# Three sum-product row pairs instead of two in the second feed-forward matmul, with its own step orders and a third buffer for the left-hand sums

A Trainium2 kernel in Tile, reviewed for correctness before it was run.

## The reference

~~~python
import jax, jax.numpy as jnp
from jax import lax
import numpy as np
D_MODEL = 2048
BATCH = 1
SEQ = 256
DEPTH = 2
GRID_W = 64
HEAD_DIM = 128
NA_HEADS = D_MODEL // HEAD_DIM
NA_WIN_ROWS = 8
NA_WIN_COLS = 16
DIL_GROUPS = ((128, 1), (512, 4), (2048, 16))
DIL_HEADS = 8
ROPE_THETA = 500000.0
ROPE_DIM = HEAD_DIM // 4
D_FF = 4 * D_MODEL
N_MIXERS = 2
BLOCK_Q = 128
EPS = 1e-6
NEG = -1e30
kernel_name = "hybrid_natten_dilated_encoder"
def rms_norm(x, g):
    xf = x.astype(jnp.float32)
    y = xf * lax.rsqrt(jnp.mean(xf * xf, axis=-1, keepdims=True) + EPS)
    return (y * g.astype(jnp.float32)).astype(x.dtype)
def sq_relu_mlp(h, w1, w2):
    return jnp.square(jax.nn.relu(h @ w1)) @ w2
def neighbourhood_attention(h, w_qkv, rpb, w_o):
    B, T, _ = h.shape
    rows = T // GRID_W
    kh = min(NA_WIN_ROWS, rows)
    kw = NA_WIN_COLS
    qkv = (h @ w_qkv).reshape(B, rows, GRID_W, 3, NA_HEADS, HEAD_DIM)
    q = qkv[:, :, :, 0] * (HEAD_DIM ** -0.5)
    k = qkv[:, :, :, 1]
    v = qkv[:, :, :, 2]
    cols = np.arange(GRID_W)
    col_start = np.clip(cols - kw // 2, 0, GRID_W - kw)
    col_mask = (cols[None, :] >= col_start[:, None]) & (cols[None, :] < col_start[:, None] + kw)
    col_idx = np.clip(cols[None, :] - cols[:, None] + NA_WIN_COLS - 1, 0, 2 * NA_WIN_COLS - 2)
    rpb_cols = rpb[:, :, col_idx].transpose(0, 2, 1, 3)
    mask = jnp.asarray(col_mask)[:, None, :]
    def one_row(r):
        rs = jnp.clip(r - kh // 2, 0, rows - kh)
        q_r = lax.dynamic_index_in_dim(q, r, axis=1, keepdims=False)
        k_r = lax.dynamic_slice_in_dim(k, rs, kh, axis=1)
        v_r = lax.dynamic_slice_in_dim(v, rs, kh, axis=1)
        row_off = rs + jnp.arange(kh) - r
        bias = jnp.take(rpb_cols, row_off + NA_WIN_ROWS - 1, axis=2)
        s = jnp.einsum('bqhd,brwhd->bhqrw', q_r, k_r).astype(jnp.float32)
        s = s + bias.astype(jnp.float32)[None]
        s = jnp.where(mask, s, NEG)
        p = jax.nn.softmax(s, axis=(-2, -1))
        return jnp.einsum('bhqrw,brwhd->bqhd', p.astype(v.dtype), v_r)
    out = lax.map(one_row, jnp.arange(rows))
    out = out.transpose(1, 0, 2, 3, 4).reshape(B, T, NA_HEADS * HEAD_DIM)
    return out @ w_o
def apply_partial_rotary(x, cos, sin):
    half = ROPE_DIM // 2
    x1 = x[..., :half]
    x2 = x[..., half:ROPE_DIM]
    return jnp.concatenate([x1 * cos - x2 * sin, x2 * cos + x1 * sin, x[..., ROPE_DIM:]], axis=-1)
def banded_attention(q, k, v, half):
    L, hd = q.shape[-2], q.shape[-1]
    lead = q.shape[:-2]
    nl = len(lead)
    qb = min(BLOCK_Q, L)
    nb = -(-L // qb)
    pad = nb * qb - L
    qp = jnp.pad(q, [(0, 0)] * nl + [(0, pad), (0, 0)]).reshape(*lead, nb, qb, hd)
    kp = jnp.pad(k, [(0, 0)] * nl + [(half, half + pad), (0, 0)])
    vp = jnp.pad(v, [(0, 0)] * nl + [(half, half + pad), (0, 0)])
    idx = np.arange(nb)[:, None] * qb + np.arange(qb + 2 * half)[None, :]
    kb = jnp.take(kp, idx, axis=-2)
    vb = jnp.take(vp, idx, axis=-2)
    qpos = np.arange(nb)[:, None] * qb + np.arange(qb)[None, :]
    kpos = idx - half
    valid = ((np.abs(kpos[:, None, :] - qpos[:, :, None]) <= half)
             & (kpos[:, None, :] >= 0) & (kpos[:, None, :] < L))
    s = jnp.einsum('...nqd,...nkd->...nqk', qp, kb).astype(jnp.float32)
    s = jnp.where(jnp.asarray(valid), s, NEG)
    lse = jax.nn.logsumexp(s, axis=-1)
    p = jnp.exp(s - lse[..., None])
    o = jnp.einsum('...nqk,...nkd->...nqd', p.astype(v.dtype), vb)
    o = o.reshape(*lead, nb * qb, hd)[..., :L, :]
    lse = lse.reshape(*lead, nb * qb)[..., :L]
    return o, lse
def dilated_attention(h, w_qkv, w_o):
    B, T, _ = h.shape
    G = len(DIL_GROUPS)
    qkv = (h @ w_qkv).reshape(B, T, G, 3, DIL_HEADS, HEAD_DIM)
    pos = jnp.arange(T, dtype=jnp.float32)
    inv_freq = ROPE_THETA ** (-jnp.arange(0, ROPE_DIM, 2, dtype=jnp.float32) / ROPE_DIM)
    ang = pos[:, None] * inv_freq[None, :]
    cos = jnp.cos(ang)[:, None, :].astype(h.dtype)
    sin = jnp.sin(ang)[:, None, :].astype(h.dtype)
    outs, lses = [], []
    for g, (window, dil) in enumerate(DIL_GROUPS):
        L = T // dil
        n_side = (window // 2) // dil
        def split(t):
            return t.reshape(B, L, dil, DIL_HEADS, HEAD_DIM).transpose(0, 3, 2, 1, 4)
        q = apply_partial_rotary(qkv[:, :, g, 0], cos, sin) * (HEAD_DIM ** -0.5)
        k = apply_partial_rotary(qkv[:, :, g, 1], cos, sin)
        v = qkv[:, :, g, 2]
        o, lse = banded_attention(split(q), split(k), split(v), n_side)
        outs.append(o.transpose(0, 3, 2, 1, 4).reshape(B, T, DIL_HEADS, HEAD_DIM))
        lses.append(lse.transpose(0, 3, 2, 1).reshape(B, T, DIL_HEADS))
    wts = jax.nn.softmax(jnp.stack(lses, axis=0), axis=0)
    o = jnp.einsum('gbth,gbthd->bthd', wts.astype(h.dtype), jnp.stack(outs, axis=0))
    return o.reshape(B, T, DIL_HEADS * HEAD_DIM) @ w_o
def setup_inputs(seed: int = 0) -> dict:
    key = jax.random.key(seed)
    ks = jax.random.split(key, 16)
    f32 = jnp.float32
    G = len(DIL_GROUPS)
    def w(k, shape, fan_in):
        return jax.random.normal(k, shape, f32) * (fan_in ** -0.5)
    def gain(k):
        return 1.0 + 0.02 * jax.random.normal(k, (D_MODEL,), f32)
    return {
        "x": jax.random.normal(ks[0], (BATCH, SEQ, D_MODEL), f32),
        "na_norm": gain(ks[1]),
        "na_wqkv": w(ks[2], (D_MODEL, 3 * NA_HEADS * HEAD_DIM), D_MODEL),
        "na_rpb": 0.1 * jax.random.normal(ks[3], (NA_HEADS, 2 * NA_WIN_ROWS - 1, 2 * NA_WIN_COLS - 1), f32),
        "na_wo": w(ks[4], (NA_HEADS * HEAD_DIM, D_MODEL), NA_HEADS * HEAD_DIM),
        "ffn0_norm": gain(ks[5]),
        "ffn0_w1": w(ks[6], (D_MODEL, D_FF), D_MODEL),
        "ffn0_w2": w(ks[7], (D_FF, D_MODEL), D_FF),
        "dil_norm": gain(ks[8]),
        "dil_wqkv": w(ks[9], (D_MODEL, G * 3 * DIL_HEADS * HEAD_DIM), D_MODEL),
        "dil_wo": w(ks[10], (DIL_HEADS * HEAD_DIM, D_MODEL), DIL_HEADS * HEAD_DIM),
        "ffn1_norm": gain(ks[11]),
        "ffn1_w1": w(ks[12], (D_MODEL, D_FF), D_MODEL),
        "ffn1_w2": w(ks[13], (D_FF, D_MODEL), D_FF),
        "final_norm": gain(ks[14]),
    }
def reference(x, na_norm, na_wqkv, na_rpb, na_wo, ffn0_norm, ffn0_w1, ffn0_w2,
              dil_norm, dil_wqkv, dil_wo, ffn1_norm, ffn1_w1, ffn1_w2, final_norm):
    mixer_norms = (na_norm, dil_norm)
    ffns = ((ffn0_norm, ffn0_w1, ffn0_w2), (ffn1_norm, ffn1_w1, ffn1_w2))
    for i in range(DEPTH):
        m = i % N_MIXERS
        hn = rms_norm(x, mixer_norms[m])
        if m == 0:
            x = x + neighbourhood_attention(hn, na_wqkv, na_rpb, na_wo)
        else:
            x = x + dilated_attention(hn, dil_wqkv, dil_wo)
        g, w1, w2 = ffns[i]
        x = x + sq_relu_mlp(rms_norm(x, g), w1, w2)
    return rms_norm(x, final_norm)
_drawn_inputs = setup_inputs
def setup_inputs(seed=0):
    import zlib
    import numpy as np
    out = dict(_drawn_inputs(seed))
    spreads = {}
    factors = {'na_norm': 7.214,
     'na_rpb': 2.717,
     'ffn0_norm': 2.935,
     'dil_norm': 8.0,
     'ffn1_norm': 12.824,
     'final_norm': 7.816}
    for name, (base, spread) in spreads.items():
        noise = np.random.default_rng([zlib.crc32(name.encode()), seed]).standard_normal(out[name].shape)
        drawn = base * np.exp(spread * noise) if base else spread * noise
        out[name] = __import__('jax').numpy.asarray(drawn.astype(out[name].dtype))
    for name, factor in factors.items():
        out[name] = (out[name] * factor).astype(out[name].dtype)
    return out
~~~

## The kernel before

This version passed the check below.

Parts that the change does not touch are left out, as marked.

~~~python
from contextlib import ExitStack
import concourse.bass as bass
import concourse.tile as tile
from concourse import mybir
from concourse.masks import make_identity
from concourse._compat import with_exitstack
F32 = mybir.dt.float32
F32R = mybir.dt.float32r
AF = mybir.ActivationFunctionType
ALU = mybir.AluOpType
AX = mybir.AxisListType
P = 128
T = 256
D = 2048
KT = D // P
NB = D // 512
HD = 128
DFF = 8192
EPS = 1e-6
SCALE = HD ** -0.5
GRID_W = 64
ROWS = T // GRID_W
RPB = 15 * 31
# ... lines 24 to 34 left out
def tile_encoder(ctx: ExitStack, tc: tile.TileContext, ins, out):
    nc = tc.nc
    const = ctx.enter_context(tc.tile_pool(name="const", bufs=1))
    xpool = ctx.enter_context(tc.tile_pool(name="xpool", bufs=4))
    opool = ctx.enter_context(tc.tile_pool(name="opool", bufs=4))
    wpool = ctx.enter_context(tc.tile_pool(name="wpool", bufs=3))
    hlpool = ctx.enter_context(tc.tile_pool(name="hlpool", bufs=4))
    small = ctx.enter_context(tc.tile_pool(name="small", bufs=4))
    psum = ctx.enter_context(tc.tile_pool(name="psum", bufs=1, space=bass.MemoryType.PSUM))
    ctx.enter_context(tc.manual_schedule())
    x = const.tile([P, 2, D], F32, name="x")
    ident = const.tile([P, P], F32, name="ident")
    make_identity(nc, ident)
    warm = const.tile([P, 1], F32, name="warm")
    nc.vector.memset(warm, 1.0)
    nc.scalar.sqrt(warm, warm)
    gT = const.tile([P, 4, KT], F32, name="gT")
    namask = const.tile([P, GRID_W], F32, name="namask")
    banks = psum.tile([P, 8, 512], F32, name="banks")
    class Part:
        pool = guard = None
        def begin(self, name):
            self.end()
            self.name = name
            self.guard = tc.tile_pool(name=name, bufs=1, reuse_waits="tile")
            self.pool = self.guard.__enter__()
        def end(self):
            if self.guard is not None:
                self.guard.__exit__(None, None, None)
# ... lines 64 to 66 left out
    def scratch(shape, name):
        if part.name[0] == "f":
            return part.pool.tile(shape, F32, name=name, tag="t", bufs=2)
        return part.pool.tile(shape, F32, name=name, tag="p", bufs=5)
# ... lines 71 to 87 left out
    def load(i):
        if i >= len(steps):
            return
        s = steps[i]
        s.w = wpool.tile([P, 4, 512], F32, name="w", tag="w")
# ... lines 93 to 101 left out
    def two_parts(s, u):
        hi = hlpool.tile([P, 2, 512], F32R, name="wh", tag="wh")
        lo = hlpool.tile([P, 2, 512], F32R, name="wl", tag="wl")
        for a in range(2):
            s.hi[2 * u + a], s.lo[2 * u + a] = hi[:, a, :], lo[:, a, :]
        return hi, lo
    def prep(i, n):
        if i >= len(steps):
            return
        s = steps[i]
        if s.kind == "x":
            prep_x(s, n)
        elif n in (1, 3):
# ... lines 115 to 119 left out
            if i == 0:
                for a in range(2):
                    split(hi[:, a], lo[:, a], part[:, a])
            else:
                split(hi, lo, part)
    def prep_x(s, n):
        w = s.w
        if n == 0:
            t = s.sums = part.pool.tile([P, 4, 512], F32, name="sums", tag="sums", bufs=1)
# ... lines 129 to 131 left out
        elif n == 1:
            hi, lo = two_parts(s, 1)
            split(hi, lo, w[:, 2:4, :])
            s.hs = part.pool.tile([P, 4, 512], F32R, name="hs", tag="hs", bufs=2)
            nc.scalar.copy(s.hs, s.sums)
        elif n == 2:
            ls = part.pool.tile([P, 4, 512], F32R, name="ls", tag="ls", bufs=2)
            subtract(nc.vector, ls, s.sums, s.hs.bitcast(F32))
            for a in range(4):
                s.hi[4 + a], s.lo[4 + a] = s.hs[:, a, :], ls[:, a, :]
        else:
            hi, lo = two_parts(s, 0)
            split(hi[:, 1, :], lo[:, 1, :], w[:, 1, :])
    def block(w, k, c):
        return w[k, c // 512].rearrange("p (a n) -> p a n", n=512)
    def split(dst_hi, dst_lo, src):
        nc.scalar.copy(dst_hi, src)
# ... lines 149 to 153 left out
    def gemm_cols(w, col, xT, nk, done):
        acc = {}
        made = []
        for k in range(nk):
            def quarter(s, n, k=k):
                if k == 0:
# ... lines 160 to 163 left out
                    js, parts = range(n // 2 * 2, n // 2 * 2 + 2), range(n % 2 * 2, n % 2 * 2 + 2)
                else:
                    js, parts = range(4), (n,)
                for j in js:
                    o = acc[j // 2][:, j % 2, :]
                    cs = slice(j * P, (j + 1) * P)
                    for a in parts:
                        xt = xT[k][:, a]
                        first = k == 0 and a == 0
                        last = k == nk - 1 and a == 3
                        nc.tensor.matmul(o, s.hi[a][:, cs], xt.rearrange("p h t -> p (h t)"),
                                         start=first, stop=False)
                        nc.tensor.matmul(o[:, :T], s.lo[a][:, cs], xt[:, 0, :],
                                         start=False, stop=last)
            s = Step("a", [(block(w, k, col), 0, 4)], quarter)
            steps.append(s)
            made.append(s)
        for j in range(2):
            def ev(j=j):
                b = part.pool.tile([P, 2, T], F32, name="b", tag="b", bufs=2)
                nc.scalar.copy(b, acc[j][:, :, T:])
                z = part.pool.tile([P, 2, T], F32, name="z", tag="z", bufs=2)
# ... lines 186 to 188 left out
        made[-1].post.append(lambda: done([acc[("z", j)] for j in range(2)]))
        return made
    def products(o, s, xt, a, ts_, start, stop):
        xh, xl = xt[:, a, 0, ts_], xt[:, a, 1, ts_]
        three(o, (xh, xl), (s.hi[a], s.lo[a]), start, stop)
    def gemm_rows(w, col, xT, ks, acc, first_k, last_k):
        made = []
        for k in ks:
            def quarter(s, a, k=k):
                if k == first_k and a == 0:
                    pair = ps.acc()
                    for tb in range(2):
                        acc[tb] = pair[:, tb, :]
                for tb in range(2):
                    products(acc[tb], s, xT[k], a, slice(tb * P, (tb + 1) * P),
                             k == first_k and a == 0, k == last_k and a == 3)
            s = Step("a", [(block(w, k, col), 0, 4)], quarter)
            steps.append(s)
            made.append(s)
        return made
    def sum_banks():
        if ps.order is None:
            l = ps.pair
            a, b = (l + 1) % 3, (l + 2) % 3
            ps.order = [2 * a, 2 * a + 1, 2 * b, 2 * b + 1, 6, 7, 2 * l, 2 * l + 1]
        order, ps.order = ps.order, ps.order[4:] + ps.order[:4]
        ps.spare = order[4:]
        return {q: order[n] for n, q in enumerate(("2", "4", "S", "3", "1", "6", "7", "5"))}
    STD = {(0, 0): "2", (0, 1): "3", (1, 0): "4", (1, 1): "S"}
    def gemm_pair(w, cp, A, sums_of, order, finish, split_end=False):
        made, q = [], {}
        first_x = [n for n, o in enumerate(order) if o[0] == "x"]
        touched = set()
        def left(pair, which):
            t, u = A[pair // 2], 2 * (pair % 2)
            if which in ("S2", "S3", "S4"):
                c = sums_of[pair]
                return [c[:, h, ("S3", "S2", "S4").index(which), :] for h in range(2)]
            a, ts_ = {"A11": (0, 0), "A12": (1, 0), "S1": (0, 1), "A21": (0, 1), "A22": (1, 1)}[which]
            return [t[:, u + a, h, ts_ * P:(ts_ + 1) * P] for h in range(2)]
        def product(bank, a, b, last):
            if not q:
                q.update({k: banks[:, n, :] for k, n in sum_banks().items()})
            three(q[bank], a, b, bank not in touched, last)
            touched.add(bank)
        X = (("1", "A11", 2), ("2", "A12", 3), ("6", "S2", 6), ("7", "S3", 4), ("5", "S1", 5), ("4", "A22", 7),
             ("3", "S4", 1))
        for n, (kind, pair) in enumerate(order):
            k, u = pair // 2, pair % 2
            loads = [(w[k, 2 * cp + c].rearrange("p (a n) -> p a n", n=512)[:, 2 * u:2 * u + 2, :],
                      2 - 2 * c, 4 - 2 * c) for c in (1, 0)]
            if kind == "x":
                def quarter(s, m, pair=pair, n=n):
                    for bank, a, b in X[2 * m:2 * m + 2]:
                        product(bank, left(pair, a), (s.hi[b], s.lo[b]), n == first_x[-1] and bank in "1567")
            else:
                def quarter(s, m, pair=pair, n=n):
                    tb, c = ((0, 0), (1, 0), (1, 1), (0, 1))[m]
                    for kk in range(2):
                        b = 2 * (1 - c) + kk
                        a = (("A11", "A12"), ("A21", "A22"))[tb][kk]
                        product(STD[tb, c], left(pair, a), (s.hi[b], s.lo[b]), n == len(order) - 1 and kk == 1)
            s = Step(kind, loads, quarter)
            s.even = pair % 2 == 0
            steps.append(s)
            made.append(s)
        if split_end:
            ends = made[-2:]
            for e, s in enumerate(ends):
                def quarter(s, m, e=e):
                    tb, m = m // 2, m % 2
                    pair = order[len(order) - 2 + m][1]
                    for kk in range(2):
                        b = 2 * (1 - e) + kk
                        a = (("A11", "A12"), ("A21", "A22"))[tb][kk]
                        product(STD[tb, e], left(pair, a), (ends[m].hi[b], ends[m].lo[b]), m == 1 and kk == 1)
                s.quarters = quarter
        def begin(m):
            if m == 0:
                C = q["C"] = part.pool.tile([P, 4, 512], F32, name="C", tag="C")
# ... lines 269 to 273 left out
            elif m == 2:
                add(nc.vector, q["C"][:, 1, :], q["U"], q["5"])
            else:
                add(nc.vector, q["C"][:, 3, :], q["C"][:, 2, :], q["5"])
        def end(m):
            C = q["C"]
# ... lines 280 to 283 left out
            elif m == 2:
                add(nc.vector, C[:, 3, :], C[:, 3, :], q["S"])
            else:
                add(nc.vector, C[:, 1, :], C[:, 1, :], q["3"])
        s = made[first_x[-1] + 1]
        for m in range(4):
            s.after[m].append(lambda m=m: begin(m))
            if not split_end:
                made[-1].after[m].append(lambda m=m: end(m))
        finish(made, q)
        return made
    class Norm:
        def __init__(self, n, perm, pairs=()):
            self.n, self.perm = n, perm
            self.pairs, self.sums = pairs, {}
            self.xT = [None] * NB
            self.ss = small.tile([P, 2, NB], F32, name="ss", tag="ss", bufs=2)
        def squares(self, c):
# ... lines 302 to 311 left out
        def parts(self, c, half):
            if half == 0:
                self.xT[c] = xpool.tile([P, 4, 2, T], F32R, name="xT", tag="xT")
            xT = self.xT[c]
            if 2 * c + half in self.pairs:
                raw = scratch([P, 2, T], "gx")
# ... lines 318 to 320 left out
                self.sums[2 * c + half] = part.pool.tile([P, 2, 3, P], F32R, name="xs", tag="xs", bufs=len(self.pairs))
                sums_and_parts(raw, xT, half, self.sums[2 * c + half])
                return
            for which, a in [(which, 2 * half + a) for which in ("hi", "lo") for a in range(2)]:
                src = self.tp[:, a % 2, :]
                hi, lo = xT[:, a, 0, :], xT[:, a, 1, :]
                if self.perm:
                    src = src.rearrange("p (j s r) -> p r s j", s=4, r=4)
# ... lines 329 to 333 left out
                elif self.perm:
                    gx = scratch([P, T], "gx")
                    nc.vector.tensor_scalar(out=gx.rearrange("p (r s j) -> p r s j", s=4, r=4), in0=src,
                                            scalar1=g, scalar2=None, op0=ALU.mult)
                    nc.vector.tensor_tensor(out=xT[:, a, 1, :], in0=gx, in1=xT[:, a, 0, :].bitcast(F32),
                                            op=ALU.subtract)
                else:
                    nc.vector.scalar_tensor_tensor(out=lo, in0=src, scalar=g, in1=hi.bitcast(F32),
                                                   op0=ALU.mult, op1=ALU.subtract)
        def rstd(self):
            r = rsqrt_mean(self.ss)
            self.r = r
            self.rw = small.tile([P, 2, P], F32, name="rw", tag="rw", bufs=1)
# ... lines 347 to 352 left out
        def rows_out(self):
            self.bc = small.tile([P, T], F32, name="rbc", tag="rbc", bufs=1)
# ... lines 355 to 364 left out
        def cols_out(self):
            self.r = small.tile([P, 2], F32, name="rstd", tag="rstd", bufs=2)
            nc.vector.tensor_copy(self.r, self.r_ps[:, 0, 0:4].rearrange("p (t u) -> p t u", u=2)[:, :, 0])
    def sums_and_parts(raw, t, half, sums):
        c = scratch([P, 3, P], "c")
        a11, a21, a12, a22 = raw[:, 0, :P], raw[:, 0, P:], raw[:, 1, :P], raw[:, 1, P:]
# ... lines 371 to 375 left out
        nc.scalar.copy(hi, raw)
        nc.scalar.copy(sums[:, 0], c)
        subtract(nc.vector, lo, raw, hi.bitcast(F32))
        subtract(nc.vector, sums[:, 1], c, sums[:, 0].bitcast(F32))
    def rsqrt_mean(ss):
        a = small.tile([P, 2], F32, name="ms", tag="ms", bufs=2)
        nc.vector.tensor_reduce(out=a, in_=ss, op=ALU.add, axis=AX.X)
        nc.vector.tensor_scalar(out=a, in0=a, scalar1=1.0 / D, scalar2=EPS, op0=ALU.mult, op1=ALU.add)
        r = small.tile([P, 2], F32, name="rstd", tag="rstd", bufs=2)
        nc.scalar.sqrt(r, a)
        nc.vector.reciprocal(r, r)
        u = small.tile([P, 2], F32, name="ru", tag="ru", bufs=2)
# ... lines 388 to 390 left out
        nc.vector.tensor_tensor(out=r, in0=r, in1=u, op=ALU.mult)
        return r
    def add_rows(made, col_block, acc, norm, chunk_done):
        cs = slice(col_block * 512, (col_block + 1) * 512)
        for tb in range(2):
            made[-1].evac.append(lambda tb=tb: nc.vector.tensor_tensor(
                out=x[:, tb, cs], in0=x[:, tb, cs], in1=acc[tb], op=ALU.add))
        if norm is not None:
            made[-1].post.append(lambda: norm().squares(col_block))
        if chunk_done is not None:
            chunk_done(made[-1], col_block)
    later = []
# ... lines 403 to 412 left out
    def pending_norm(get, bc):
        def chunk_done(step, c, delay=0):
# ... lines 415 to 418 left out
            if c == NB - 1:
# ... lines 420 to 422 left out
                if get().perm:
                    at(i + 3, lambda: get().cols(), lambda: get().cols_out())
        return chunk_done
    norms = [Norm(0, False), None, None, None]
    n0 = norms[0]
    na_oT = [None] * 4
    rpb = ins["rpb"]
    def split_v(acc, r):
        hi = part.pool.tile([P, 2, 512], F32R, name="v", tag="mid", bufs=9)
        lo = part.pool.tile([P, 2, 512], F32R, name="v", tag="mid", bufs=9)
        for tb in range(2):
            nc.scalar.activation(hi[:, tb, :], acc[tb], AF.Copy, scale=r[:, tb:tb + 1])
        for tb in range(2):
            nc.vector.scalar_tensor_tensor(out=lo[:, tb, :], in0=acc[tb], scalar=r[:, tb:tb + 1],
                                           in1=hi[:, tb, :].bitcast(F32), op0=ALU.mult, op1=ALU.subtract)
        return hi, lo
    class NaHeads:
        def __init__(self, c):
            self.c = c
        def load_bias(self, h):
            if h == 0:
                pool, tag = ((opool, "o"), (part.pool, "bias"))[self.c % 2]
                self.bias = pool.tile([P, 4, 6, GRID_W], F32, name="bias", tag=tag)
            for e in range(2):
# ... lines 447 to 453 left out
        def qk(self, which):
            t = [part.pool.tile([P, 4, T], F32R, name="qk", tag="mid", bufs=9) for _ in range(2)]
            setattr(self, which, t)
            scale = SCALE if which == "q" else 1.0
            def done(zs):
                for z in zs:
# ... lines 460 to 462 left out
                for j, z in enumerate(zs):
                    split(t[0][:, 2 * j:2 * j + 2, :], t[1][:, 2 * j:2 * j + 2, :], z)
            return done
        def v_out(self, acc):
            self.v = split_v(acc, n0.r)
# ... lines 468 to 473 left out
        def s1_post(self, h):
            p = part.pool.tile([P, 2, T], F32, name="p", tag="p", bufs=5)
# ... lines 476 to 488 left out
        def s2_post(self, h):
            t = [part.pool.tile([P, 2, T], F32R, name="pT", tag="p", bufs=5) for _ in range(2)]
# ... lines 491 to 499 left out
        def s3_post(self, h):
            if na_oT[self.c] is None:
                na_oT[self.c] = opool.tile([P, 4, 2, T], F32R, name="oT", tag="o")
            t = na_oT[self.c]
            split(t[:, h, 0, :], t[:, h, 1, :], self.o[:, 0, :])
    def softmax(p):
        m = small.tile([P, 2], F32, name="m", tag="m")
        nc.vector.tensor_reduce(out=m, in_=p, op=ALU.max, axis=AX.X, negate=True)
        z = small.tile([P, 2], F32, name="sum", tag="sum")
        for tb in range(2):
            nc.scalar.activation(p[:, tb, :], p[:, tb, :], AF.Exp, bias=m[:, tb:tb + 1],
                                 accum_out=z[:, tb:tb + 1])
        nc.vector.reciprocal(z, z)
        for tb in range(2):
            nc.vector.tensor_scalar(out=p[:, tb, :], in0=p[:, tb, :], scalar1=z[:, tb:tb + 1], scalar2=None,
                                    op0=ALU.mult)
    wqkv = ins["na_wqkv"]
    NA_TASKS = ("s1", 0), ("s1", 1), ("s2", 0), ("s1", 2), ("s3", 0), ("s2", 1), ("s1", 3), ("s3", 1), \
        ("s2", 2), ("s3", 2), ("s2", 3), ("s3", 3)
    for c in range(4):
        H = NaHeads(c)
        H.done = {}
        for n, which in enumerate("qk"):
            made = gemm_cols(wqkv, n * D + c * 512, n0.xT, 4, lambda zs, H=H, which=which: H.done[which](zs))
            made[-1].evac.insert(0, lambda H=H, which=which: H.done.__setitem__(which, H.qk(which)))
        i = steps.index(made[0])
        for h in range(4):
            at(i + h, None, lambda H=H, h=h: H.load_bias(h))
        acc = {}
        made = gemm_rows(wqkv, 2 * D + c * 512, n0.xT, range(4), acc, 0, 3)
        made[-1].evac.append(lambda H=H, acc=acc: H.v_out(acc))
        i = steps.index(made[0])
        at(i, None, H.mask_bias)
        for n, (task, h) in enumerate(NA_TASKS):
            at(i + 1 + n, lambda H=H, h=h, task=task: getattr(H, task + "_pe")(h),
               lambda H=H, h=h, task=task: getattr(H, task + "_post")(h))
    def out_rows(w, xT, nk, norm, chunk_done, order):
        accs = [{} for _ in range(NB)]
        for c, k in order:
            made = gemm_rows(w, c * 512, xT, [k], accs[c], 0, nk - 1)
            if k == nk - 1:
                add_rows(made, c, accs[c], norm, chunk_done)
    def begin_norm(n, perm, pairs=()):
        norms[n] = Norm(n, perm, pairs)
        return pending_norm(lambda: norms[n], n == 2)
    FF_PAIRS = (3, 5)
    FF_ORDER = [("x" if k in FF_PAIRS else "s", k) for k in range(8)]
    FF_LAST = [FF_ORDER[k] for k in (0, 1, 3, 2, 5, 4, 6, 7)]
    parts = {len(steps) + 9: "feed-forward"}
    out_rows(ins["na_wo"], na_oT, 4, lambda: norms[1], begin_norm(1, False, FF_PAIRS),
             [(c, k) for c in range(3) for k in range(3)] + [(c, 3) for c in range(3)] + [(3, k) for k in range(4)])
    def ffn(norm, w1, w2, next_norm, next_done):
        for g in range(4):
            hT, sums = [None] * 4, {}
            def hidden(made, q, cp, hT=hT, sums=sums):
                i = steps.index(made[-1]) + 1
                def squared_relu(tb, n):
                    c = q["C"][:, 2 * tb + n, :]
                    nc.scalar.activation(c, c, AF.Relu, scale=norm.r[:, tb:tb + 1])
                    nc.scalar.activation(c, c, AF.Square)
                for m, (tb, n) in enumerate(((0, 0), (1, 0), (1, 1), (0, 1))):
                    at_after(i, m, lambda tb=tb, n=n: squared_relu(tb, n))
                for r in range(4):
                    held = {}
                    def pe(r=r, held=held):
                        held["t"] = t = ps.misc()
                        for a in range(2):
                            f = 2 * r + a
                            for tb in range(2):
                                nc.tensor.transpose(t[:, a, tb * P:(tb + 1) * P],
                                                    q["C"][:, 2 * tb + f // 4, f % 4 * P:(f % 4 + 1) * P], ident)
                    def post(r=r, held=held):
                        c, half, pair = 2 * cp + r // 2, r % 2, 4 * cp + r
                        if half == 0:
                            hT[c] = opool.tile([P, 4, 2, T], F32R, name="hT", tag="o")
                        if pair in FF_PAIRS:
                            raw = scratch([P, 2, T], "h")
                            nc.scalar.copy(raw, held["t"])
                            sums[pair] = part.pool.tile([P, 2, 3, P], F32R, name="hs", tag="hsum", bufs=len(FF_PAIRS))
                            sums_and_parts(raw, hT[c], half, sums[pair])
                        else:
                            to = hT[c][:, 2 * half:2 * half + 2]
                            split(to[:, :, 0, :], to[:, :, 1, :], held["t"])
                    at(i + 1 + r // 2, pe, post, quarter=r % 2 * 2)
            for cp in range(2):
                gemm_pair(w1, 2 * g + cp, norm.xT, norm.sums, FF_ORDER, lambda made, q, cp=cp: hidden(made, q, cp))
            w2g = w2[4 * g:4 * (g + 1)]
            last = g == 3
            def residual(made, q, cp):
                if last and next_norm() in fin and cp == 1:
                    def early():
                        add(nc.vector, x[:, 0, D // 2:], x[:, 0, D // 2:], both(q, 0))
                        subtract(nc.vector, x[:, 1, D // 2:D - 512], x[:, 1, D // 2:D - 512], q["C"][:, 2, :])
                        add(nc.vector, x[:, 1, D - 512:], x[:, 1, D - 512:], q["C"][:, 3, :])
                    made[-3].evac.append(early)
                    for tb in range(2):
                        made[-2].evac.append(lambda tb=tb: add(
                            nc.vector, x[:, tb, D // 2:D - 512], x[:, tb, D // 2:D - 512], q[STD[tb, 0]]))
                    made[-2].post.append(lambda: fin[0].squares(NB - 2))
                    made[-1].after[1].append(lambda: fin[0].finish(0, q["3"]))
                    made[-1].after[3].append(lambda: fin[0].finish(1, q["S"]))
                    return
                def rows(tb):
                    to = x[:, tb, cp * 1024:(cp + 1) * 1024]
                    add(nc.vector, to, to, both(q, tb))
                made[-1].evac.append(lambda: rows(1))
                made[-1].evac.append(lambda: rows(0))
                if last:
                    for c in (2 * cp, 2 * cp + 1):
                        made[-1].post.append(lambda c=c: next_norm().squares(c))
                        if next_done is not None:
                            next_done(made[-1], c, c % 2)
            def both(q, tb):
                return q["C"][:, 2 * tb:2 * tb + 2, :].rearrange("p a n -> p (a n)")
            for cp in range(2):
                end = last and next_norm() in fin and cp == 1
                gemm_pair(w2g, cp, hT, sums, FF_LAST if end else FF_ORDER,
                          lambda made, q, cp=cp: residual(made, q, cp), split_end=end)
    ffn(norms[1], ins["ffn0_w1"], ins["ffn0_w2"], lambda: norms[2], begin_norm(2, True))
    parts[len(steps)] = "attention"
    n2 = norms[2]
    dil_oT = [None] * 2
    rope = {}
    def load_rope():
        for name in ("rope_c", "rope_s"):
            rope[name] = part.pool.tile([32, T], F32, name=name)
            nc.scalar.dma_start(rope[name], ins[name])
    def make_rope():
        dm = part.pool.tile([P, 2, 512], F32, name="dmask", tag="mid", bufs=9)
        nc.scalar.dma_start(dm, ins["dmask"].rearrange("p (t k) -> p t k", t=2))
        rope["mask"] = dm
        for which, scale in (("q", SCALE), ("k", 1.0)):
            a = part.pool.tile([P, T], F32, name="ra", tag="ra" + which)
            b = part.pool.tile([32, T], F32, name="rb", tag="rb" + which)
            nc.vector.tensor_scalar(out=a, in0=n2.bc, scalar1=scale, scalar2=None, op0=ALU.mult)
            nc.vector.tensor_tensor(out=b, in0=a[:32], in1=rope["rope_s"], op=ALU.mult)
            nc.vector.tensor_tensor(out=a[:32], in0=a[:32], in1=rope["rope_c"], op=ALU.mult)
            rope[which] = (a, b)
    SWAP = [(i + 16) % 32 for i in range(32)]
    class DilHeads:
        def __init__(self, hh):
            self.hh = hh
            self.q, self.k, self.v, self.sc = {}, {}, {}, {}
        def qk(self, which, g):
            dt = F32R if g == 0 else F32
            t = [part.pool.tile([P, 4, T], dt, name="qk", tag="mid", bufs=9) for _ in range(2 if g == 0 else 1)]
            getattr(self, which)[g] = t
            a, b = rope[which]
            def turn(j, z):
                o = z if g == 0 else t[0][:, 2 * j:2 * j + 2, :]
                sh = part.pool.tile([32, 2, T], F32, name="sh", tag="p", bufs=5)
                nc.vector.stream_shuffle(sh, z[:32], SWAP)
                nc.vector.tensor_tensor(out=sh, in0=sh, in1=b.unsqueeze(1).to_broadcast([32, 2, T]), op=ALU.mult)
                nc.vector.tensor_tensor(out=o, in0=z, in1=a.unsqueeze(1).to_broadcast([P, 2, T]), op=ALU.mult)
                nc.vector.tensor_tensor(out=o[:32], in0=o[:32], in1=sh, op=ALU.add)
            def parts(j, z):
                if g == 0:
                    split(t[0][:, 2 * j:2 * j + 2, :], t[1][:, 2 * j:2 * j + 2, :], z)
            def done(zs):
                late.append(lambda: turn(0, zs[0]))
                late.append(lambda: [turn(1, zs[1]), parts(0, zs[0])])
                late.append(lambda: parts(1, zs[1]))
            return done
        def v_out(self, g, acc):
            if g == 0:
                self.v[g] = split_v(acc, n2.r)
                return
            t = part.pool.tile([P, 2, 512], F32, name="v", tag="mid", bufs=9)
            self.v[g] = t
            for tb in range(2):
                nc.scalar.activation(t[:, tb, :], acc[tb], AF.Copy, scale=n2.r[:, tb:tb + 1])
        def s1_pe(self, h, g):
            s = ps.misc()
            self.s = s
            n = T if g == 0 else P
            for tb in range(2):
                blk = slice(tb * P, (tb + 1) * P)
                keys = slice(0, T) if g == 0 else blk
                q, k = [t[:, h, blk] for t in self.q[g]], [t[:, h, keys] for t in self.k[g]]
                if g == 0:
                    three(s[:, tb, :], q, k, True, True)
                else:
                    nc.tensor.matmul(s[:, tb, :n], q[0], k[0], start=True, stop=True)
        def s1_post(self, h, g):
            if h % 2 == 0 and g == 0:
                self.sc[h // 2] = opool.tile([P, 2, 2, 512], F32, name="sc", tag="o")
            p = self.sc[h // 2][:, h % 2]
            ks = (slice(0, 256), slice(256, 384), slice(384, 512))[g]
            n = T if g == 0 else P
            nc.vector.tensor_tensor(out=p[:, :, ks], in0=self.s[:, :, :n], in1=rope["mask"][:, :, ks], op=ALU.add)
            if g == 2:
# ... lines 691 to 700 left out
        def s2_post(self, h):
            pT = part.pool.tile([P, 4, T], F32R, name="dpT", tag="mid", bufs=9)
            hi, lo = pT[:, 0:2, :], pT[:, 2:4, :]
            t = part.pool.tile([P, 2, T], F32, name="dpTd", tag="p", bufs=5)
# ... lines 705 to 707 left out
        def s3_pe(self, h):
            o = ps.misc()
            self.o = o
            hi, lo, pT = getattr(self, f"pT{h}")
            hs = slice(h * P, (h + 1) * P)
            for kt in range(2):
                three(o[:, 0, :], [v[:, kt, hs] for v in self.v[0]], [hi[:, kt, :], lo[:, kt, :]], kt == 0, False)
            for g in (1, 2):
                for tb in range(2):
                    blk = slice(tb * P, (tb + 1) * P)
                    nc.tensor.matmul(o[:, 0, blk], self.v[g][:, tb, hs], pT[:, g - 1, blk], start=False,
                                     stop=(g == 2 and tb == 1))
        def s3_post(self, h):
            if dil_oT[self.hh] is None:
                dil_oT[self.hh] = opool.tile([P, 4, 2, T], F32R, name="oT", tag="o")
# ... lines 723 to 728 left out
    wd = ins["dil_wqkv"]
    at(len(steps), None, load_rope)
    at(len(steps) + 2, None, make_rope)
    for hh in range(2):
        H = DilHeads(hh)
        H.done = {}
        begins = []
        for g in range(3):
            for n, which in enumerate("qk"):
                made = gemm_cols(wd, g * 3072 + n * 1024 + hh * 512, n2.xT, 4,
                                 lambda zs, H=H, which=which, g=g: H.done[which, g](zs))
                made[-1].evac.insert(0, lambda H=H, which=which, g=g: H.done.__setitem__((which, g), H.qk(which, g)))
            begins.append(steps.index(made[-1]) + 1)
        for g in range(3):
            acc = {}
            made = gemm_rows(wd, g * 3072 + 2048 + hh * 512, n2.xT, range(4), acc, 0, 3)
            made[-1].evac.append(lambda H=H, g=g, acc=acc: H.v_out(g, acc))
        for g in range(3):
            for h in range(4):
                at(begins[g] + 2 + h, lambda H=H, h=h, g=g: H.s1_pe(h, g), lambda H=H, h=h, g=g: H.s1_post(h, g))
        for h in range(4):
            at(begins[2] + 7 + h, lambda H=H, h=h: H.s2_pe(h), lambda H=H, h=h: H.s2_post(h))
            at(begins[2] + 12 + h // 2, lambda H=H, h=h: H.s3_pe(h), lambda H=H, h=h: H.s3_post(h),
               quarter=(1, 3)[h % 2])
    parts[len(steps) + 2] = "feed-forward"
    out_rows(ins["dil_wo"], dil_oT, 2, lambda: norms[3], begin_norm(3, False, FF_PAIRS),
             [(0, 0), (1, 0), (0, 1), (1, 1), (2, 0), (2, 1), (3, 0), (3, 1)])
    class Final:
        perm = False
        def __init__(self):
            self.ss = small.tile([P, 2, NB], F32, name="ss", tag="ss", bufs=2)
            self.part = small.tile([P, 2], F32, name="part", tag="part", bufs=1)
            self.o_v = out.rearrange("(t p) d -> p t d", p=P)
        def load(self):
            self.g = xpool.tile([P, D], F32, name="gf", tag="xT")
# ... lines 764 to 781 left out
        def finish(self, tb, acc):
# ... lines 783 to 785 left out
            ms = small.tile([P, 1], F32, name="fms", tag="fms", bufs=2)
            nc.vector.tensor_scalar(out=ms, in0=self.ss[:, tb, NB - 1:], scalar1=1.0 / D,
                                    scalar2=self.part[:, tb:tb + 1], op0=ALU.mult, op1=ALU.add)
            r = small.tile([P, 1], F32, name="fr", tag="fr", bufs=2)
            nc.scalar.sqrt(r, ms)
            nc.vector.reciprocal(r, r)
            u = small.tile([P, 1], F32, name="fu", tag="fu", bufs=2)
            nc.vector.scalar_tensor_tensor(out=u, in0=r, scalar=ms, in1=r, op0=ALU.mult, op1=ALU.mult)
            nc.vector.scalar_tensor_tensor(out=r, in0=u, scalar=-3.0, in1=r, op0=ALU.add, op1=ALU.mult)
            for c in range(NB):
# ... lines 796 to 799 left out
                elif c == NB - 1:
                    nc.vector.scalar_tensor_tensor(out=x[:, tb, cs], in0=x[:, tb, cs], scalar=r, in1=self.g[:, cs],
                                                   op0=ALU.mult, op1=ALU.mult)
                else:
                    nc.scalar.activation(x[:, tb, cs], x[:, tb, cs], AF.Copy, scale=r)
                nc.sync.dma_start(self.o_v[:, tb, cs], x[:, tb, cs])
    fin.append(Final())
    at(len(steps) + 113, None, fin[0].load)
    at(len(steps) + 117, None, fin[0].halve)
    ffn(norms[3], ins["ffn1_w1"], ins["ffn1_w2"], lambda: fin[0], None)
    for i, pe, post, q in later:
        if pe is None:
            steps[i].post.append(post)
        else:
            steps[i].tasks[q].append((pe, post))
    for i, n, f in later_after:
        steps[i].after[n].append(f)
    def load_x(begin, end):
        nc.sync.dma_start(x[:, :, begin:end], x_in[:, :, begin:end])
    nc.scalar.dma_start(gT, ins["gains"].rearrange("p (n k) -> p n k", k=KT))
    load(0)
# ... lines 821 to 842 left out
    for i, s in enumerate(steps):
# ... lines 844 to 848 left out
        for n in range(4):
# ... lines 850 to 852 left out
            for f in s.after[n]:
                f()
            if i == 0 and n in (1, 2):
                prep(1, 2 * n - 1)
            elif i in (1, 2):
                if n == 2:
                    prep(i + 2, 1)
            elif i and n < 3:
                prep(i + 2, n)
            for pe, post in s.tasks[n]:
# ... lines 863 to 873 left out
        run_late()
        if i < len(steps) - 2:
            s.w = s.hi = s.lo = s.hs = s.sums = s.pair = None
    part.end()
_WEIGHTS = ["na_wqkv", "na_wo", "ffn0_w1", "ffn0_w2", "dil_wqkv", "dil_wo", "ffn1_w1", "ffn1_w2"]
def _constants():
# ... lines 880 to 897 left out
    cos, sin = np.cos(ang).astype(np.float32), np.sin(ang).astype(np.float32)
    return {
        "namask": na,
        "dmask": dm,
# ... lines 902 to 904 left out
def kernel(**inputs):
# ... lines 906 to 921 left out
    ins = {
        name: nc.dram_tensor(f"in_{name}_dram", a.shape, mybir.dt.from_np(a.dtype), kind="ExternalInput").ap()
        for name, a in data.items()
    }
    out = nc.dram_tensor("out_0_dram", (T, D), F32, kind="ExternalOutput").ap()
    with tile.TileContext(nc) as tc:
        tile_encoder(tc, ins, out)
    r = run_bass_kernel_spmd(nc, [{f"in_{name}_dram": a for name, a in data.items()}], core_ids=[0])
    return r.results[0]["out_0_dram"].reshape(1, T, D)
~~~

## The change

The feed-forward matmuls run most contraction pairs directly and a few through a seven-product scheme, which needs fewer TensorE passes. This version keeps pairs 3 and 5 for the `w1` matmul and adds pair 6 for the `w2` matmul through `FF_PAIRS2`, with one more `hsum` buffer to hold its sums. `ff_order` builds the step list. Each `w2` call takes an order suited to its place: natural order where PSUM banks are still lent to transposes, an earlier start for the special pairs where they are not, and a separate order for the final call with the split end.

~~~diff
--- before.py
+++ after.py
@@ -541,11 +541,11 @@
                 add_rows(made, c, accs[c], norm, chunk_done)
     def begin_norm(n, perm, pairs=()):
         norms[n] = Norm(n, perm, pairs)
         return pending_norm(lambda: norms[n], n == 2)
-    FF_PAIRS = (3, 5)
-    FF_ORDER = [("x" if k in FF_PAIRS else "s", k) for k in range(8)]
-    FF_LAST = [FF_ORDER[k] for k in (0, 1, 3, 2, 5, 4, 6, 7)]
+    def ff_order(pairs, order=range(8)):
+        return [("x" if k in pairs else "s", k) for k in order]
+    FF_PAIRS, FF_PAIRS2 = (3, 5), (3, 5, 6)
     parts = {len(steps) + 9: "feed-forward"}
     out_rows(ins["na_wo"], na_oT, 4, lambda: norms[1], begin_norm(1, False, FF_PAIRS),
              [(c, k) for c in range(3) for k in range(3)] + [(c, 3) for c in range(3)] + [(3, k) for k in range(4)])
     def ffn(norm, w1, w2, next_norm, next_done):
@@ -571,19 +571,19 @@
                     def post(r=r, held=held):
                         c, half, pair = 2 * cp + r // 2, r % 2, 4 * cp + r
                         if half == 0:
                             hT[c] = opool.tile([P, 4, 2, T], F32R, name="hT", tag="o")
-                        if pair in FF_PAIRS:
+                        if pair in FF_PAIRS2:
                             raw = scratch([P, 2, T], "h")
                             nc.scalar.copy(raw, held["t"])
-                            sums[pair] = part.pool.tile([P, 2, 3, P], F32R, name="hs", tag="hsum", bufs=len(FF_PAIRS))
+                            sums[pair] = part.pool.tile([P, 2, 3, P], F32R, name="hs", tag="hsum", bufs=len(FF_PAIRS2))
                             sums_and_parts(raw, hT[c], half, sums[pair])
                         else:
                             to = hT[c][:, 2 * half:2 * half + 2]
                             split(to[:, :, 0, :], to[:, :, 1, :], held["t"])
                     at(i + 1 + r // 2, pe, post, quarter=r % 2 * 2)
             for cp in range(2):
-                gemm_pair(w1, 2 * g + cp, norm.xT, norm.sums, FF_ORDER, lambda made, q, cp=cp: hidden(made, q, cp))
+                gemm_pair(w1, 2 * g + cp, norm.xT, norm.sums, ff_order(FF_PAIRS), lambda made, q, cp=cp: hidden(made, q, cp))
             w2g = w2[4 * g:4 * (g + 1)]
             last = g == 3
             def residual(made, q, cp):
                 if last and next_norm() in fin and cp == 1:
@@ -612,9 +612,10 @@
             def both(q, tb):
                 return q["C"][:, 2 * tb:2 * tb + 2, :].rearrange("p a n -> p (a n)")
             for cp in range(2):
                 end = last and next_norm() in fin and cp == 1
-                gemm_pair(w2g, cp, hT, sums, FF_LAST if end else FF_ORDER,
+                order = (0, 3, 1, 5, 6, 2, 4, 7) if end else (0, 3, 1, 5, 2, 6, 4, 7) if cp and not last else range(8)
+                gemm_pair(w2g, cp, hT, sums, ff_order(FF_PAIRS2, order),
                           lambda made, q, cp=cp: residual(made, q, cp), split_end=end)
     ffn(norms[1], ins["ffn0_w1"], ins["ffn0_w2"], lambda: norms[2], begin_norm(2, True))
     parts[len(steps)] = "attention"
     n2 = norms[2]
~~~

## The check

The check is the build for the chip, then a run in the instruction-level simulator with its race detector on. The run must end, and the outputs must be finite and agree with the reference within bounds. The ways it can end:

A. it passes
B. a data race: two accesses to the same memory (SBUF, PSUM or DRAM) that nothing orders, a PSUM bank conflict among them
C. a semaphore race: a wait that different increments can meet, or an increment or clear that is not ordered with a wait and can change what the wait sees
D. deadlock or hang: instructions wait on each other for ever, whether the build finds the cycle, the simulator stops, or the run times out
E. NaN or inf turns up in an output or on the way
F. wrong values: finite, but they differ from the reference by more than the check allows
G. a read of memory that was never written or still holds another tile's data, or an access out of bounds
H. the build refuses the kernel: no space, an operand or instruction that the hardware rules do not allow, or a check of the builder such as low-precision accumulation
I. the chip stops the program with an error

## The review, before the run

**Step placement in `gemm_pair` (most risk).** The combination of the product banks is queued by `s = made[first_x[-1] + 1]` and `s.after[m].append(lambda m=m: begin(m))`. The closing additions go to `made[-1].after[m].append(lambda m=m: end(m))`. This is sound only if the step that runs `begin` comes before the last step.

Positions of the "x" steps and of `begin`:
- `w1`, pairs (3,5), natural order: x at 3 and 5, `begin` on step 6, `end` on step 7. Safe, as before.
- `w2`, cp=1, not last, order (0,3,1,5,2,6,4,7): x at 1, 3, 5; `begin` on 6, `end` on 7. Safe.
- Final call, order (0,3,1,5,6,2,4,7): x at 1, 3, 4; `begin` on 5. `made[-3].evac.append(early)` is also step 5, so C is complete there. The last two steps are both "s", as the split end needs. Safe.
- `w2` with `range(8)` (every cp=0, and cp=1 of the last group of the first feed-forward): x at 3, 5, 6; `begin` lands on step 7, which is `made[-1]`.

In that last case both lists belong to one step. The driver's `for f in s.after[n]: f()` interleaves them: begin0, end0, begin1, end1, begin2, end2, begin3, end3.

`end(2)` executes `add(nc.vector, C[:, 3, :], C[:, 3, :], q["S"])`. The intended producer of that quarter is `begin(3)`: `add(nc.vector, q["C"][:, 3, :], q["C"][:, 2, :], q["5"])`, which comes one quarter later.

C is a fresh tile from `begin(0)` in tag "C", a one-slot pool whose slot last held the `w1` cp=1 result. Unless the elided lines park U in `C[:, 3]`, the read finds bytes of the earlier C tile. This first happens in group 0, cp=0 of the first `w2`.

The values are wrong whatever the memory check says. `begin(3)` overwrites the S contribution, and it reads `C[:, 2]` after `end(1)` should have folded bank "4" into it. Semaphores do not help, because program order itself is wrong.

**SBUF space.** `hsum` grows from 2 to 3 × 3072 B.
- Fixed pools: const about 17 KiB, xT 32, o 32, w 24, wh and wl 32, small under 3, so about 140 KiB.
- Feed-forward part: t 4, sums 8, hs 16, ls 16, C 8, xs 6, hsum 9, so 67 KiB.
- The total is about 207 KiB, against roughly 208 KiB usable per the Trainium skill's "SBUF — State Buffer". It is tight but appears to fit.

**PSUM banks.** `sum_banks` rotates the eight banks; "2", "4", "S", "3" take the previous call's "1", "6", "7", "5". Late evacuation at step 7 only stalls the next matmul on tracked dependencies. In cp=0 the hidden transposes run in steps 1 and 2, before the first x at 3. Stop flags go to "1567" at the last x and, in the calls without the split end, to the standard banks at step 7. No bank race found.

**Adjacent x steps (5, 6).** Prep runs two steps ahead. `sums` (one buffer) is last read at quarter 2, before the next step's quarter 0. `hs` and `ls` have two buffers for two live steps. No cycle found.

**Sums of pair 6.** `pair in FF_PAIRS2` with r=2, cp=1 gives half 0, and `sums_and_parts` takes `half` as an argument. It is produced in step 2 of the next call and used at step 6. Three `hsum` buffers cover three pairs, and the next group allocates only after both `w2` calls. Safe.

**`norm.sums`.** It still uses `FF_PAIRS` on both sides. Safe.

**Least trust:** `range(8)` with pair 6, where `begin` and `end` share a step and `C[:, 3, :]` is read before it is written.

Chances: A 3%, B 2%, C 1%, D 2%, E 4%, F 28%, G 53%, H 6%, I 1%.

Forecast: G.

## The result

The version read memory that it had not written, or went out of bounds.

~~~text
RuntimeError: Attempt to read data for sbuf tensor C_4492 (id: 686) accessed memory that's potentially conflicting with
  - C_4097 (line 268, id: 622)
~~~

## The repair

A later version passed the same check. Against the failing version:

~~~diff
--- before.py
+++ after.py
@@ -281,19 +281,19 @@
                 add(nc.vector, C[:, 0, :], C[:, 0, :], q["2"])
             elif m == 1:
                 subtract(nc.vector, C[:, 2, :], q["4"], C[:, 2, :])
             elif m == 2:
                 add(nc.vector, C[:, 3, :], C[:, 3, :], q["S"])
             else:
                 add(nc.vector, C[:, 1, :], C[:, 1, :], q["3"])
         s = made[first_x[-1] + 1]
         for m in range(4):
-            s.after[m].append(lambda m=m: begin(m))
+            s.after[0 if s is made[-1] else m].append(lambda m=m: begin(m))
             if not split_end:
                 made[-1].after[m].append(lambda m=m: end(m))
         finish(made, q)
         return made
     class Norm:
         def __init__(self, n, perm, pairs=()):
             self.n, self.perm = n, perm
             self.pairs, self.sums = pairs, {}
             self.xT = [None] * NB
~~~

## Why

**The fault.** `gemm_pair` builds the tile C in four steps, `begin(0)` to `begin(3)`, and closes it in four, `end(0)` to `end(3)`. The `begin` steps go to the step after the last "x" pair, `s = made[first_x[-1] + 1]`, and the `end` steps to `made[-1]`. Nothing says that these are two different steps.

Before the change, the last "x" was at index 5 of eight, or 4 in `FF_LAST`, so `begin` ran on step 6 or 5 and `end` on step 7 (with the split end, `end` is not queued). The change adds pair 6 with `FF_PAIRS2 = (3, 5, 6)`. Under `range(8)` the last "x" is index 6, and `made[7]` is `made[-1]`. That order is used for cp=0 of all four groups in both feed-forwards, and for cp=1 of the last group of the first one: 9 of the 16 `w2` calls.

In those calls each list `after[m]` holds `begin(m)` followed by `end(m)`. With `for f in s.after[n]: f()` the sequence is begin0, end0, begin1, end1, begin2, end2, begin3, end3.

`end(2)` is `add(nc.vector, C[:, 3, :], C[:, 3, :], q["S"])`. The first visible write of `C[:, 3, :]` is in `begin(3)`, one quarter later. Tag "C" names no `bufs`, and the part pool has `bufs=1`, so this C sits in the slot of an earlier C. The read meets the old bytes, and the simulator reports C_4492 conflicting with C_4097, allocated at line 268.

**Why it is this read.** The message does not name the slice, and the bodies of `begin(0)` and `begin(1)` are left out. The other `end` reads can be excluded:
- `end(0)` reads `C[:, 0, :]`. The repaired version still runs it straight after `begin(0)`, and passes.
- `end(1)` reads `C[:, 2, :]`. Neither `begin(2)` nor `begin(3)` writes that quarter, so it must be written by `begin(0)` or `begin(1)`, both earlier.
- `end(3)` reads `C[:, 1, :]`, which `begin(2)` writes earlier.

**The values were wrong too.** `begin(3)` sets `C[:, 3, :]` to `C[:, 2, :]` plus bank "5". This discards the "S" term that `end(2)` added, and uses a `C[:, 2, :]` that `end(1)` had already turned into bank "4" minus itself.

**The repair.** One line changes: `s.after[0 if s is made[-1] else m].append(lambda m=m: begin(m))`. Where the two steps coincide, all four `begin` steps go to quarter 0. The appending loop still alternates, so the order becomes begin0, end0, begin1, begin2, begin3, then end1, end2, end3 in their own quarters.

`begin(3)` now precedes `end(2)`, and reads `C[:, 2, :]` before `end(1)` changes it. This cures the arithmetic as well as the read; the run agreed with the reference. `end(0)` still runs before `begin(1)`, which is harmless only if `begin(1)` does not need `C[:, 0, :]` untouched. The passing run supports that.

**What has nothing to do with it.** The third `hsum` buffer, the `pair in FF_PAIRS2` test, `ff_order(FF_PAIRS)` for `w1` and the two reordered lists are untouched by the repair and pass. In those lists the last "x" is at index 5 or 4.

**Not settled.** The message does not say which call raised it. In code order the first affected one is cp=0 of the first `w2`, whose predecessor in the slot is the second `w1` call's C.

## On a chip

It would do harm: by the order of the code, `end(2)` would add to stale SBUF bytes, and `begin(3)` would then overwrite that quarter with a sum that lacks "S" and uses an already altered `C[:, 2, :]`. `rows(1)` would add the wrong quarter to `x`, probably finite and without an error. This rests on the code; no chip run is shown.

## The review in hindsight

The review was right in cause and letter. The deciding step was to compute the index of the last "x" for each order separately, rather than only for the new hand-written ones: "`begin` lands on step 7, which is `made[-1]`". It then wrote out the interleaved sequence and matched the read in `end(2)` with the write in `begin(3)`.

It left one escape open: "Unless the elided lines park U in `C[:, 3]`". The lines that would close it are left out, so the caution was fair; the run closed it. It also saw that the values would be wrong apart from the memory check, which the visible lines of `begin(3)` and `end(1)` bear out.

## What to carry to other kernels

When work is attached to positions computed from a list, such as "the step after the last special one" and "the last step", compute both for every list the change can pass in, the default included. Where the two positions meet, write out the merged order of the callbacks and check that each read follows its write. A tile in a single-slot tag can make such a slip a read of the previous tile, and program order on one engine cannot put it right.
